# A change to a kernel

A Trainium2 kernel in raw Bass. Each change is traced through the code before it is run; then its result is given, and at the end why.

## The inputs

From the reference program:

~~~python
D_MODEL = 2048
BATCH = 1
SEQ = 256
DEPTH = 1
N_MEM = 256
NORM_EPS = 1e-6
SSD_WIDTH = D_MODEL // 2
SSD_HEAD_DIM = 64
SSD_HEADS = SSD_WIDTH // SSD_HEAD_DIM
SSD_GROUPS = 2
SSD_HEADS_PER_GROUP = SSD_HEADS // SSD_GROUPS
SSD_STATE = 128
SSD_CONV = 4
SSD_CHUNK = 128
SSD_CONV_DIM = SSD_WIDTH + 2 * SSD_GROUPS * SSD_STATE
SSD_IN = SSD_WIDTH + SSD_CONV_DIM + SSD_HEADS
RWKV_WIDTH = D_MODEL - SSD_WIDTH
RWKV_HEAD_DIM = 64
RWKV_HEADS = RWKV_WIDTH // RWKV_HEAD_DIM
RWKV_DECAY_RANK = 96
RWKV_AAA_RANK = 96
RWKV_GATE_RANK = 256
RWKV_IN = 3 * RWKV_WIDTH + RWKV_DECAY_RANK + RWKV_AAA_RANK + RWKV_GATE_RANK
RWKV_LN_EPS = 64e-5
MIX_WIDTH = SSD_WIDTH + RWKV_WIDTH
D_IN = SSD_IN + RWKV_IN
XATTN_HEADS = 4
XATTN_HEAD_DIM = D_MODEL // XATTN_HEADS
D_FF = 4 * D_MODEL
GRID_W = 64
CTX_LEN = 256
D_MIX = D_MODEL
HEAD_DIM = 128
NA_WIDTH = D_MIX // 2
NA_HEADS = NA_WIDTH // HEAD_DIM
NA_KH = 8
NA_KW = 16
FN_WIDTH = D_MIX // 4
FN_GROUPS = 4
HY_ORDER = 2
HY_BANDS = 16
def setup_inputs(seed=0):
    out = dict(first_inputs(seed))
    for name, value in second_inputs(seed + 1).items():
        if name != "x":
            out[name + "_2"] = value
    return out
def setup_inputs(seed=0):
    import zlib
    import numpy as np
    out = dict(_drawn_inputs(seed))
    spreads = {}
    factors = {'norm_mix_g': 2.709,
     'ssd_conv_b': 6.753,
     'ssd_norm_g': 4.999,
     'rwkv_w2': 7.308,
     'rwkv_a0': 4.184,
     'rwkv_k_k': 4.581,
     'rwkv_k_a': 3.123,
     'rwkv_ln_w': 8.0,
     'rwkv_ln_b': 8.0,
     'norm_x_g': 8.0,
     'norm_mem_g': 8.0,
     'norm_ffn_g': 3.398,
     'final_norm_g': 2.852,
     'norm1_g_2': 8.0,
     'norm2_g_2': 21.844,
     'na_rpb_2': 64.0,
     'hy_conv_b_2': 40.078,
     'hy_b1_2': 7.274,
     'hy_b2_2': 8.0,
     'hy_freq_2': 8.0,
     'hy_bias_2': 8.0,
     'mix_norm_g_2': 35.392,
     'ffn_conv_b_2': 24.304,
     'final_norm_g_2': 20.679}
    for name, (base, spread) in spreads.items():
        noise = np.random.default_rng([zlib.crc32(name.encode()), seed]).standard_normal(out[name].shape)
        drawn = base * np.exp(spread * noise) if base else spread * noise
        out[name] = jnp.asarray(drawn.astype(out[name].dtype))
    for name, factor in factors.items():
        out[name] = (out[name] * factor).astype(out[name].dtype)
    return out
~~~

## The kernel

This version passes the check below. Parts that the changes do not touch are left out, as marked.

~~~python
from contextlib import ExitStack
from itertools import accumulate, islice
import concourse.bass as bass
from concourse import mybir
F32 = mybir.dt.float32
F32R = mybir.dt.float32r
ACT = mybir.ActivationFunctionType
ALU = mybir.AluOpType
AX_X = mybir.AxisListType.X
ADD, SUB, MUL, MAX, MIN = ALU.add, ALU.subtract, ALU.mult, ALU.max, ALU.min
P = 128
T = 256
# ... lines 13 to 35 left out
MATS = ["ident", "ones", "bones"]
MATS1 = ["cm", "l1", "t1", "t2", "t4", "t8", "t16", "t32", "strict", "incl"]
def offsets(items):
    out, at = {}, 0
# ... lines 40 to 46 left out
    def up(self, *points):
        self.n += self.by
        for point in points:
            self.points[point] = self.n
        return self.sem, self.by
    def at(self, *point):
        return self.sem, self.points.get(point[0] if len(point) == 1 else point, self.by)
    def now(self):
        return self.sem, self.n
# ... lines 56 to 110 left out
    for _ in range(n):
# ... lines 112 to 116 left out
    for _ in range(n):
# ... lines 118 to 133 left out
def bc(ap, axis, shape):
    return ap.unsqueeze(axis).to_broadcast(shape)
def build(nc, A_, out):
    top = ExitStack()
    with top:
# ... lines 139 to 144 left out
        def scope(side="left"):
            st = ExitStack()
            return st, lambda name, shape, dt=F32: st.enter_context(nc.sbuf_tensor(name, shape, dt, side=side))
        base, new = scope()
        PSUM = top.enter_context(nc.psum_tensor("psum", [P, 8, 512], F32))
# ... lines 150 to 156 left out
        MT = new("mats", [P, len(MATS) * P])
# ... lines 158 to 161 left out
        ident, ones, bones = (MT[:, i * P:(i + 1) * P] for i in range(3))
# ... lines 163 to 242 left out
        XT = new("xt", [P, 16, T])
# ... lines 244 to 301 left out
        TMA = new("tma", [P, 8, T])
        ACA = new("acca", [P, T])
        SQA = new("sqa", [P, 2, T])
        RSA = new("rsa", [P, 2, T])
# ... lines 306 to 314 left out
        def col(name, j=0, rows=P):
            return PK[0:rows, off[name] + j:off[name] + j + 1]
# ... lines 317 to 323 left out
        res, xat, ctx, ff1, sn = (Stage(count, n) for n in ("res", "xattn", "ctx", "ffn1", "norm2"))
# ... lines 325 to 329 left out
        d_xt, d_kx, d_cx, d_ms, d_df, d_fc, d_sp, d_out = (landing(n) for n in ("xt", "kx", "cx", "ms", "df", "fc", "sp", "out"))
# ... lines 331 to 397 left out
        def view(t, i):
            _, m, n = chunks[i]
# ... lines 400 to 402 left out
        def final(name):
# ... lines 404 to 410 left out
        def product_done(e, name):
            e.wait_ge(*mm.at("chunk", final(name)))
# ... lines 413 to 457 left out
        def gemm_p(e, blocks, pairs, need, starts=None, carry=None):
            for bi, (g, c0, n, ids) in enumerate(blocks):
                at = starts(n) if starts else [128 * j for j in range(n // 128)]
                for ci, (i, k0, m) in enumerate(ids):
# ... lines 462 to 468 left out
                    for j, s in enumerate(at):
                        for r, (XH, XL) in enumerate(pairs):
                            q = j * len(pairs) + r
                            o = tile_of(g, q)
                            for kk in range(m):
                                k = k0 + kk
                                last = i == ids[-1][0] and kk == m - 1
                                e.matmul(o, w_hi[:, kk, s:s + 128], XH[:, k, :], start=k == 0 and q % 2 == 0, stop=False,
                                         skip_group_check=True)
# ... lines 478 to 518 left out
        def gemm_tok_p(e, blocks, lhs, need):
            for bi, (g, c0, n, ids) in enumerate(blocks):
                for i, k0, m in ids:
# ... lines 522 to 527 left out
                    for r, (XH, XL, sl) in enumerate(lhs):
                        o = tok_tile(g, r, n)
                        for kk in range(m):
                            k = k0 + kk
                            last = i == ids[-1][0] and kk == m - 1
                            e.matmul(o, XH[:, k, sl], w_hi[:, kk, 0:n], start=k == 0 and r * n % 512 == 0, stop=False,
                                     skip_group_check=True)
# ... lines 535 to 557 left out
        def ada_first_a(e):
            for g in range(4):
                e.dma_start(X0[:, 4 * g:4 * g + 4, :], A_["x"][:, 4 * g:4 * g + 4, :]).then_inc(*d_x0[g].up("all"))
            e.dma_start(MT[:, :], A_["mats"]).then_inc(*d_mt.up("all"))
# ... lines 562 to 565 left out
        def ada_first_v(e):
            e.wait_ge(*d_mt.at("all"))
            e.reduce_max(CB[:, :], ident.rearrange("p (c r) -> p r c", r=32)[:, 0:2, :], AX_X).then_inc(*ada.v.up("comb"))
# ... lines 569 to 610 left out
        def modulation_v(e, n):
            e.wait_ge(*ada.p.at("mod", n))
            e.tensor_tensor(MOD[:, 4 * n:4 * n + 4, :], PSUM[:, ada_bank(n), 0:8].rearrange("p (n c) -> p n c", c=2),
                            bc(cols_of("ada_b", 4 * n, 4), 2, [P, 4, 2]), ADD).then_inc(*ada.v.up(("mod", n)))
# ... lines 615 to 622 left out
        def rows_v(e, n, ci, ids):
# ... lines 624 to 636 left out
            if ci == 7:
                e.wait_ge(*ada.v.now())
                e.tensor_tensor(a[:, 0, :], a[:, 0, :], a[:, 1, :], ADD).then_inc(*ada.v.up(("acc", n)))
# ... lines 640 to 651 left out
        def gather_p(e, n, acc):
            e.wait_ge(*ada.v.at("acc", n))
# ... lines 654 to 656 left out
        def mod_p(e, name, acc, weight=None):
# ... lines 658 to 666 left out
        def norm_a(e, s, src, tmp, rs, n_eps, H, gain=None, shift=None, need=None):
# ... lines 668 to 677 left out
            e.wait_ge(*s.p.at("ss"))
            e.activation(rs, PSUM[:, 4, 0:T], ACT.Sqrt, bias=col("eps6"), scale=1.0 / 2048).then_inc(*s.a.up("rt"))
            yield
            yield from normed_a(e, s, tmp, H, gain, shift)
        def normed_a(e, s, tmp, H, gain, shift):
            for g in range(4):
# ... lines 684 to 687 left out
                e.wait_ge(*s.v.at("scaled", g))
# ... lines 689 to 712 left out
        def norm_p(e, s, tmp, need=None):
# ... lines 714 to 722 left out
            x.then_inc(*s.p.up("ss"))
# ... lines 724 to 730 left out
        def norm_v(e, s, src, tmp, rs, H, L, gain, shift, free=None, gains=None):
# ... lines 732 to 737 left out
            e.wait_ge(*s.a.at("rt"))
            e.reciprocal(rs, rs).then_inc(*s.v.up("rs"))
# ... lines 740 to 744 left out
        def normed_v(e, s, src, tmp, rs, H, L, gain, shift):
# ... lines 746 to 749 left out
            for g in range(4):
# ... lines 751 to 758 left out
                x.then_inc(*s.v.up(("scaled", g)))
# ... lines 760 to 766 left out
        def sums_a(e, s, src, tmp, rs, rc=None, weight=None):
# ... lines 768 to 775 left out
            e.wait_ge(*s.p.at("ss"))
# ... lines 777 to 779 left out
            x.then_inc(*s.a.up("rt"))
# ... lines 781 to 787 left out
        def sums_p(e, s, tmp, column=False, weight=None):
# ... lines 789 to 796 left out
            x.then_inc(*s.p.up("ss"))
            yield weight
        def sums_v(e, s, rs, rc=None, weight=None):
            yield from idle(7, weight)
            e.wait_ge(*s.a.at("rt"))
# ... lines 802 to 804 left out
            x.then_inc(*s.v.up("rs"))
# ... lines 806 to 842 left out
        def spectrum_p(e):
            d = [HD[:, i, :] for i in range(3)]
            yield
            for layer, (wt, rhs) in enumerate(((FW1, ZT[:, :]), (FW2, d[2]))):
                if layer == 0:
                    e.wait_ge(*d_h1.at("all"))
                    e.wait_ge(*fn.a.at("rt"))
# ... lines 850 to 927 left out
        def ssd_evac_v(e, g, q, t, what):
            e.wait_ge(*mm.at("tile", g, q))
            if t == 0:
                e.wait_ge(*fn.v.at("rs"))
# ... lines 932 to 949 left out
        def ssd_v(e):
# ... lines 951 to 983 left out
            for c in range(2):
# ... lines 985 to 987 left out
                e.tensor_tensor(XD[:, c, :].rearrange("p (h d) -> p h d", d=64),
                                PSUM[:, 4 + 2 * c:6 + 2 * c, :].rearrange("p b (h d) -> p (b h) d", d=64),
                                bc(DTT[:, c, :], 2, [P, 16, 64]), MUL).then_inc(*ssd.v.up(("xd", c)))
                yield
            for c in range(2):
# ... lines 993 to 998 left out
                for b in range(4, 8):
                    h4 = slice(4 * b - 16, 4 * b - 12)
                    e.tensor_tensor(E[:, h4, :], csb[:, h4, :], bc(CST[:, c, h4], 2, [P, 4, P]), SUB).then_inc(*ssd.v.up(("seg", c, b)))
# ... lines 1002 to 1010 left out
                if c == 0:
                    e.wait_ge(*ssd.a.at("de"))
                    e.tensor_tensor(XE.rearrange("p (h d) -> p h d", d=64), XD[:, 0, :].rearrange("p (h d) -> p h d", d=64),
                                    bc(DE[:, 0, :], 2, [P, 16, 64]), MUL).then_inc(*ssd.v.up("xe"))
# ... lines 1015 to 1039 left out
            for g in range(2):
                yield
                e.wait_ge(*ssd.a.at("rg", g))
                e.reciprocal(RGS[:, g, :], RGS[:, g, :]).then_inc(*ssd.v.up())
# ... lines 1044 to 1050 left out
        def ssd_a(e):
            for n, j in enumerate(CONV):
                e.wait_ge(*ssd.v.at("conv", n))
                e.activation(XB[:, j, 3:T + 3], AC[:, j % 2, :], ACT.Silu, bias=col("conv_b", j)).then_inc(*ssd.a.up(("xs", n)))
# ... lines 1055 to 1058 left out
            e.activation(d[1], d[1], ACT.Exp, scale=-1.0).then_inc(*ssd.a.up())
            yield
            e.wait_ge(*ssd.a.now())
            e.activation(d[1], d[1], ACT.Ln, bias=col("one", rows=16)).then_inc(*ssd.a.up("ln"))
# ... lines 1063 to 1104 left out
            for g in range(2):
                e.wait_ge(*ssd.p.at("ss", g))
                e.activation(RGS[:, g, :], PSUM[:, 4 + g, 0:T], ACT.Sqrt, bias=col("eps6"), scale=1.0 / 512).then_inc(*ssd.a.up(("rg", g)))
# ... lines 1108 to 1113 left out
        def ssd_p(e):
# ... lines 1115 to 1189 left out
            for g in range(2):
# ... lines 1191 to 1193 left out
                x.then_inc(*ssd.p.up(("ss", g)))
# ... lines 1195 to 1234 left out
        def mixing_g(e):
            e.tensor_tensor(M1C[:, 1:10, 0:64], M1C[:, 1:10, 0:64], M1C[:, 1:10, 64:128], ADD).then_inc(*rw.g.up())
            e.tensor_tensor(M1C[:, 0, 0:64], ident[:, 0:64], ident[:, 64:128], ADD).then_inc(*rw.g.up("masks"))
# ... lines 1238 to 1242 left out
        def half_g(e, hf):
# ... lines 1244 to 1255 left out
            e.wait_ge(*rw.v.at("rt", hf))
# ... lines 1257 to 1281 left out
            if hf:
                e.wait_ge(*rw.p.at("s3", 1))
                e.dma_start(XT[:, :, :], A_["x"]).then_inc(*d_xt.up("all"))
            yield f"half{hf}"
        def pair_g(e, hf, tq):
# ... lines 1287 to 1301 left out
            e.tensor_tensor(EP[:, tq, :].rearrange("p (j c) -> p j c", c=64), bc(mask["eye"], 1, [P, 4, 64]),
                            bc(PCE[:, :, 1 + tq], 2, [P, 4, 64]), MUL).then_inc(*rw.g.up(("ep", *t.key)))
# ... lines 1304 to 1315 left out
        def half_v(e, hf):
# ... lines 1317 to 1336 left out
            e.wait_ge(*rw.a.at("rt", hf))
# ... lines 1338 to 1342 left out
            e.reciprocal(RN[:, 0, :], RN[:, 0, :]).then_inc(*rw.v.up(("rn", hf)))
            e.wait_ge(*rw.v.at("pce", hf))
            e.tensor_tensor(RT[:, :, :], RT[:, :, :], rr, MUL).then_inc(*rw.v.up(("rt", hf)))
# ... lines 1346 to 1375 left out
            e.reciprocal(IC[:, 0, :], IC[:, 0, :]).then_inc(*rw.v.up(("sd", hf)))
# ... lines 1377 to 1389 left out
        def pair_v(e, hf, tq):
# ... lines 1391 to 1405 left out
            e.tensor_tensor(by24(t.XT), both_banks(tq, 1), m24("t1"), MUL).then_inc(*rw.v.up())
            e.tensor_tensor(by24(t.MK), both_banks(tq, 0), m24("incl"), MUL).then_inc(*rw.v.up(("mk", *t.key)))
            e.wait_ge(rw.v.sem, rw.v.n - 1)
            e.tensor_tensor(by8(t.XT), by8(t.XT), m8("eye"), ADD).then_inc(*rw.v.up(("xt", *t.key, 1)))
            yield 0.5
            for s in LEVELS:
# ... lines 1412 to 1414 left out
                e.tensor_tensor(t.XT, t.XT, PSUM[:, t.b0, :], ADD).then_inc(*rw.v.up(("xt", *t.key, s)))
# ... lines 1416 to 1433 left out
        def half_a(e, hf):
# ... lines 1435 to 1462 left out
            e.activation(RT[:, :, :], CC[:, :, :], ACT.Exp).then_inc(*rw.a.up(("rt", hf)))
            e.activation(CC[:, :, :], CC[:, :, :], ACT.Exp, scale=-1.0).then_inc(*rw.a.up(("ec", hf)))
            yield 0.5
            e.wait_ge(*rw.p.at("n2", hf))
            e.activation(RN[:, 0, :], PSUM[:, 4, 0:T], ACT.Sqrt).then_inc(*rw.a.up(("rn", hf)))
# ... lines 1468 to 1471 left out
            for j in range(4):
                x = e.activation(U(p0 + j), U(p0 + j), ACT.Copy, scale=col("r_k", p0 + j))
# ... lines 1474 to 1484 left out
            e.activation(IC[:, 0, :], PSUM[:, 6, 0:T], ACT.Sqrt, bias=col("eps64"), scale=1.0 / 64).then_inc(*rw.a.up(("sd", hf)))
            yield
            e.wait_ge(*rw.v.at("normed", hf))
            for j in range(4):
                x = e.activation(LD[:, j, :], LD[:, j, :], ACT.Identity, scale=col("ln_w", p0 + j), bias=col("ln_b", p0 + j))
# ... lines 1490 to 1529 left out
        def to_heads(e, bank, src, what):
            for half in range(2):
                if half:
                    e.wait_ge(*rw.p.at(what, "left"))
                for j in (half, 2 + half):
                    r = slice(32 * j, 32 * j + 32)
                    for q in range(2):
                        at = 32 * j + 16 * q
                        x = e.matmul(PSUM[64 * q:64 * q + 64, bank + j // 2, T * half:T * half + T], ident[r, at:at + 1].to_broadcast([32, 64]),
# ... lines 1539 to 1625 left out
        def pair_p(e, hf, tq):
# ... lines 1627 to 1630 left out
            def turned(b, src, name, swapped=False):
                for j in range(4):
                    if swapped and j % 2:
                        for c in range(2):
                            ts = slice(128 * tq + 64 * c, 128 * tq + 64 * c + 64)
                            x = e.matmul(PSUM[64 - 64 * c:128 - 64 * c, b, 128 * j:128 * j + 128], src[:, j, ts], ident, start=True,
                                         stop=True)
                    else:
                        x = e.transpose(PSUM[:, b, 128 * j:128 * j + 128], src[:, j, tsl], ident)
# ... lines 1640 to 1650 left out
            def one(b, h, c, left, left_at, right, right_at, at, rows, out):
# ... lines 1652 to 1654 left out
            def by_parity(half, left, left_at, right, right_at, rows, out):
                for i in range(4):
                    for b, j in ((0, i // 2 * 2), (1, i // 2 * 2 + 1)):
                        q = i % 2
                        for c in range(2):
                            x = one(b0 + b, 2 * j + q, c, left, left_at, right, right_at, T * half + 128 * q + 64 * (j // 2), rows, out)
                return x
            def step_xt(h):
                for c in range(2):
                    x = one(b0, h, c, t.Z, slot, t.XT, slot, slot(h), 1, 1)
                return x
            def step_x(h):
                for c in range(2):
                    x = one(b1, h, c, t.XT, slot, t.Z, slot, slot(h), 1, 0)
                return x
            def outer(half, terms, chunks_of):
                for n, (left, left_at, right, right_at) in enumerate(terms):
                    for h in range(8):
                        q, j = h % 2, h // 2
                        for c in chunks_of:
                            x = e.matmul(PSUM[64 * q:64 * q + 64, b0 + c, T * half + 64 * j:T * half + 64 * j + 64],
                                         cell(left, c, left_at(h)), cell(right, c, right_at(h)), stop=n == len(terms) - 1,
                                         start=len(terms) == 1 or half == 0 and n == 0 and j == 0, skip_group_check=True)
# ... lines 1678 to 1734 left out
            by_parity(0, t.XT, slot, t.A, natural, 1, 0)
            by_parity(1, t.XT, slot, t.LV, slot, 1, 0).then_inc(*rw.p.up(("qw", *key)))
# ... lines 1737 to 1755 left out
        def xv_evac_a(e, g, r, bi, n, what):
# ... lines 1757 to 1759 left out
            e.activation(stage(u), tok_tile(g, r, n), ACT.Copy, scale=RC2[:, 2 * r:2 * r + 1]).then_inc(*ev_a.up((what, g)))
# ... lines 1761 to 1772 left out
        def add_v(e, name, g, q, t, what, scale=None):
            e.wait_ge(*mm.at("tile", g, q))
            for n, half in enumerate((second_of(g, q), first_of(g, q))):
                if n:
                    e.wait_ge(*ev_v.now())
                if scale is None:
                    x = e.tensor_tensor(XT[:, t, :], half, XT[:, t, :], ADD)
                else:
                    x = e.scalar_tensor_tensor(XT[:, t, :], half, scale(t), XT[:, t, :], MUL, ADD)
                x.then_inc(*(ev_v.up((what, g), ("x", name, t)) if n else ev_v.up()))
        def first_part_v(e, g, q, t, what):
            e.wait_ge(*mm.at("tile", g, q))
            e.scalar_tensor_tensor(XT[:, t, :], tile_of(g, q), MOD[:, 32 + t, 0:1], XT[:, t, :], MUL, ADD).then_inc(*ev_v.up((what, g)))
        def squares_a(e, name, t, acc, sq, key, gain=None):
            e.wait_ge(*ev_v.at("x", name, t))
            if t > 2:
                e.wait_ge(*res.g.at(key, name, t - 2))
            e.activation(acc if t == 0 else sq[:, t % 2, :], XT[:, t, :], ACT.Square,
                         scale=1.0 if gain is None else gain(t)).then_inc(*res.a.up((key, name, t)))
        def squares_g(e, name, t, acc, sq, key):
            if t:
                e.wait_ge(*res.a.at(key, name, t))
                if t > 1:
                    e.wait_ge(*res.g.at(key, name, t - 1))
                e.tensor_tensor(acc, acc, sq[:, t % 2, :], ADD).then_inc(*res.g.up((key, name, t)))
        def operand_a(e, name, t, gain):
            e.activation(GH[:, t, :], XT[:, t, :], ACT.Copy, scale=col(gain, t)).then_inc(*res.a.up(("hi", name, t)))
        def operand_v(e, name, t, gain):
            e.wait_ge(*res.a.at("hi", name, t))
            e.scalar_tensor_tensor(GL[:, t, :], XT[:, t, :], col(gain, t), GH[:, t, :].bitcast(F32), MUL,
                                   SUB).then_inc(*res.v.up(("lo", name, t)))
        def next_a(e, name, t, gain):
            squares_a(e, name, t, ACC[:, :], SQ2, "acc")
            operand_a(e, name, t, gain)
# ... lines 1807 to 1819 stand in the diff
        def factor_v(e, name, rs):
            e.wait_ge(*res.a.at("rt", name))
            e.reciprocal(rs, rs).then_inc(*res.v.up(("rs", name)))
        def xhead_p(e, hd):
            for st in range(2):
                u = 2 * hd + st
                e.wait_ge(*ev_v.at("q", 4 * hd + 3))
                if u == 0:
                    e.wait_ge(*d_kx.at("all"))
                    e.wait_ge(*res.a.at("rt", "out"))
# ... lines 1830 to 1836 left out
            for st in range(2):
# ... lines 1838 to 1840 left out
                for m in range(2):
                    x = e.transpose(PSUM[:, 4 + st, 128 * m:128 * m + 128], p[:, 128 * m:128 * m + 128], ident)
# ... lines 1843 to 1853 left out
        def xhead_v(e, hd):
# ... lines 1855 to 1862 left out
            for st in range(2):
# ... lines 1864 to 1866 left out
                e.reciprocal(s[:, 3:4], s[:, 2:3]).then_inc(*xat.v.up())
# ... lines 1868 to 1876 left out
        def xhead_a(e, hd):
            if hd == 0:
                product_done(e, "out")
            for st in range(2):
# ... lines 1881 to 1885 left out
                e.activation(TM[:, u % 4, :], PSUM[:, 4 + st, 0:T], ACT.Exp, bias=s[:, 1:2], scale=XSC,
# ... lines 1887 to 1901 left out
        def q_evac_v(e, g, q, t, what):
            e.wait_ge(*ev_a.at("q", t))
            e.tensor_tensor(QT[:, t, :], first_of(g, q), QT[:, t, :], ADD).then_inc(*ev_v.up((what, g)))
            if t == 0:
                e.wait_ge(*res.v.at("rs", "out"))
# ... lines 1907 to 1911 left out
        def up_evac_v(e, i, g, q, t, what):
# ... lines 1913 to 1915 left out
            if i == 0 and t == 0:
                e.wait_ge(*res.v.at("rs", "xo"))
            e.wait_ge(*ev_v.now())
            e.scalar_tensor_tensor(r, r, 0.0, RS[:, 0, :], MAX, MUL).then_inc(*ev_v.up(("up", i, t)))
# ... lines 1920 to 1939 left out
        def both_squares_a(e, t):
            squares_a(e, "dn3", t, ACC[:, :], SQ2, "acc")
            squares_a(e, "dn3", t, AC2[:, :], TM, "acc2", lambda t: col("final_g", t))
        def both_squares_g(e, t):
            squares_g(e, "dn3", t, ACC[:, :], SQ2, "acc")
# ... lines 1945 to 1954 left out
        def inner_a(e):
            xa, xb = SQ2[:, 0, :], SQ2[:, 1, :]
            yield from idle(2)
            factor_a(e, "dn3", RS[:, 0, :])
            yield
            e.wait_ge(*inn.v.at("xa"))
            e.activation(xb, xa, ACT.Sqrt, bias=col("eps6"), scale=1.0 / 2048).then_inc(*inn.a.up("xb"))
            yield
            yield from normed_a(e, inn, TM, GH, lambda j: GS[:, 1, j:j + 1], lambda j: MOD[:, j, 0:1])
            for _ in range(4):
                yield
        def inner_v(e):
            rx, xa, xb = RS[:, 0, :], SQ2[:, 0, :], SQ2[:, 1, :]
            yield from idle(2)
            factor_v(e, "dn3", rx)
            yield
            e.wait_ge(*res.v.now())
            e.tensor_tensor(xa, rx, rx, MUL).then_inc(*inn.v.up())
            e.wait_ge(*inn.v.now())
            e.wait_ge(*res.p.at("ss", "acc2", "dn3"))
            e.tensor_tensor(xa, xa, PSUM[:, 5, 0:T], MUL).then_inc(*inn.v.up("xa"))
            e.wait_ge(*inn.a.at("xb"))
            e.reciprocal(xb, xb).then_inc(*inn.v.up())
# ... lines 1978 to 1982 left out
            yield from normed_v(e, inn, XT, TM, RS[:, 1, :], GH, GL, None, True)
            for j in range(16):
                x = e.scalar_tensor_tensor(XT[:, j, :], XT[:, j, :], col("final_g", j), rx, MUL, MUL)
# ... lines 1986 to 2002 left out
        def na_g(e, h):
# ... lines 2004 to 2008 left out
            e.dma_start(BI[:, h % 2, :, :], A_["bias"][h].rearrange("(a p) t -> p a t", p=P)).then_inc(*d_bi[h % 2].up(("head", h)))
# ... lines 2010 to 2012 left out
            e.tensor_tensor(BI[:, h % 2, :, :], BI[:, h % 2, :, :], MS[:, :, :], ADD).then_inc(*nat.g.up(("bias", h)))
            for _ in range(8):
# ... lines 2015 to 2030 left out
        def na_turn_p(e, u):
# ... lines 2032 to 2034 left out
            for k in range(4):
                x = e.transpose(PSUM[:, 5, 128 * k:128 * k + 128], weights_of(u)[:, 128 * k:128 * k + 128], ident)
# ... lines 2037 to 2055 left out
        def na_score_v(e, u):
# ... lines 2057 to 2062 left out
            e.wait_ge(*nat.g.at("bias", h))
# ... lines 2064 to 2068 left out
        def na_share_v(e, u):
            p, s = weights_of(u), SM6[:, u % 8, :]
            e.wait_ge(*nat.a.at("e", u))
            e.reciprocal(s[:, 3:4], s[:, 2:3]).then_inc(*nat.v.up())
# ... lines 2073 to 2089 left out
        def na_exp_a(e, u):
            p, s = weights_of(u), SM6[:, u % 8, :]
            e.wait_ge(*nat.v.at("m", u))
            e.activation(p, p, ACT.Exp, bias=s[:, 1:2], accum_out=s[:, 2:3]).then_inc(*nat.a.up(("e", u)))
# ... lines 2094 to 2152 left out
        def group_a(e, a_, b_, n, bank):
            for k in range(a_, b_, 4):
# ... lines 2155 to 2160 left out
                if k:
                    e.wait_ge(*mgd.p.at("ss", k - 4))
                e.activation(TMX[:, :, :], Y2[:, k:k + 4, :], ACT.Square).then_inc(*mgd.a.up(("sq", k)))
                yield
            e.wait_ge(*mgd.p.at("ss", b_ - 4))
            if a_:
                e.wait_ge(*mgd.v.at("scaled", a_ - 4))
            e.activation(RG[:, :], PSUM[:, bank, 0:T], ACT.Sqrt, bias=col("eps6"), scale=1.0 / n).then_inc(*mgd.a.up(("rt", a_)))
            yield
        def group_p(e, a_, b_, n, bank):
            for k in range(a_, b_, 4):
                yield
                e.wait_ge(*mgd.a.at("sq", k))
                for j in range(4):
                    x = e.matmul(PSUM[:, bank, 0:T], ones, TMX[:, j, :], start=k == a_ and j == 0, stop=k + j == b_ - 1)
                x.then_inc(*mgd.p.up(("ss", k)))
            yield
        def group_v(e, a_, b_, n, bank):
            for k in range(a_, b_, 4):
                yield
            e.wait_ge(*mgd.a.at("rt", a_))
            e.reciprocal(RG[:, :], RG[:, :]).then_inc(*mgd.v.up())
            e.wait_ge(*mgd.v.now())
            for k in range(a_, b_, 4):
                for j in range(k, k + 4):
                    x = e.scalar_tensor_tensor(Y2[:, j, :], Y2[:, j, :], col("mix_g", j), RG[:, :], MUL, MUL)
                x.then_inc(*mgd.v.up(("scaled", k)))
            yield
        def merged_high(e, k):
            if k < 8:
                e.wait_ge(*mm.at("chunk", PL["fh"][-1][3][k // 2 + 1][0]))
            e.wait_ge(*mgd.v.at("scaled", k))
# ... lines 2193 to 2207 left out
        def conv_a(e, a_, b_):
            for j in range(a_, b_):
                e.wait_ge(*hyn.v.at("conv", j))
                e.activation(HY[:, j, 1:T + 1], CA[:, j % 2, :], ACT.Identity, bias=col("hy_cb", j)).then_inc(*hyn.a.up(("conv", j)))
# ... lines 2212 to 2239 left out
        def hyena_a(e):
            yield from conv_a(e, 8, 12)
            for o in range(2):
# ... lines 2243 to 2246 left out
                for _ in range(7):
# ... lines 2248 to 2262 left out
        def hyena_p(e):
            yield from idle(4)
            for o in range(2):
# ... lines 2266 to 2269 left out
                for tq in range(2):
                    for j in range(4):
                        x = e.transpose(PSUM[:, 4 + tq, 128 * j:128 * j + 128], HY[:, j, 1 + 128 * tq:129 + 128 * tq], ident)
# ... lines 2273 to 2292 left out
        def shift2(j):
            return MOD[:, 48 + j, 0:1]
        def gain2(j):
            return GS[:, 2, j:j + 1]
        def tmp2(g):
# ... lines 2298 to 2304 stand in the diff
            for g in range(1, 4):
                t = tmp2(g)
                e.wait_ge(*sn.v.at("scaled", g))
                for j in range(4):
                    x = e.activation(t[:, j, :], t[:, j, :], ACT.Identity, bias=shift2(4 * g + j), scale=gain2(4 * g + j))
                x.then_inc(*sn.a.up(("shifted", g)))
                e.wait_ge(*sn.a.now())
                e.activation(GH[:, 4 * g:4 * g + 4, :], t, ACT.Copy).then_inc(*sn.a.up(("hi", g)))
                if g < 3:
                    hi_to(e, reach(i0 + g - 1, 3))
# ... lines 2315 to 2321 stand in the diff
                                       SUB).then_inc(*sn.v.up(("lo1", j)))
# ... lines 2323 to 2335 stand in the diff
            low_one(0)
            one(2)
            low_one(1)
            one(3)
            four(1)
            low_one(2)
# ... lines 2342 to 2381 left out
        def gate_post_a(e, i, t):
# ... lines 2383 to 2386 left out
            e.activation(GA[:, t, :], CV[:, t % 2, :], ACT.Gelu_apprx_tanh, bias=col("ff_cb", gt)).then_inc(*ff2.a.up(("gelu", gt)))
# ... lines 2388 to 2402 left out
        def uu_post_a(e, i, t):
            gt = 11 * i + t
            if t == 0 and i:
                product_done(e, f"dd{i - 1}")
            e.wait_ge(*ev_v.at("u", gt))
            e.activation(FH[:, t, :], UB[:, t % 4, :], ACT.Copy).then_inc(*ff2.a.up(("hi", gt)))
# ... lines 2409 to 2412 left out
        def sync(e):
            e.dma_start(PK[:, :], A_["pack"]).then_inc(*d_pk.up("all"))
            for i in range(len(chunks)):
                j = i - NR
                if j in summed:
                    e.wait_ge(*ada.v.at("sum", j))
# ... lines 2419 to 2427 stand in the diff
            side.beside(gemm_p(e, PL["in_ssd"], [(HH, HL)], lambda e, k: e.wait_ge(*fn.v.at("lo", k // 4))), RSPEC)
            side.rest()
            e.wait_ge(*spt.a.end())
            side = Side(ssd_p(e), then(psum_of_ssd_read, e), sums_p(e, mem, TM2, True), idle(12))
            side.beside(gemm_p(e, PL["in_rwkv"], [(HH, HL)], lambda e, k: None, lambda n: [0, 96] if n == 224 else [0, 128]), 1.25)
# ... lines 2433 to 2448 left out
            for b in range(4):
                side.beside(gemm_wide_p(e, PL["xq"][2 * b:2 * b + 2], GX, lambda e, k: None if b else e.wait_ge(*res.v.at("lo", "out", k)),
                                        (lambda e, ci: ci == 3 and factor_p(e, "out", ACC[:, :])) if b == 0 else None), 1.4)
# ... lines 2452 to 2454 left out
            for _ in gemm_wide_p(e, PL["xo"][2:], HX, lambda e, k: None):
                pass
            side = Side(idle(6), norm_p(e, ctx, TM, lambda e: e.wait_ge(*res.a.at("rt", "xo"))))
            extra = mod_p(e, "ada2", ACM, WA)
            for i in range(4):
# ... lines 2460 to 2462 left out
                side.beside(weave(gemm_wide_p(e, PL[f"up{i}"], GX, lambda e, k: None if i else e.wait_ge(*res.v.at("lo", "xo", k)),
                                              (lambda e, ci: ci == 3 and factor_p(e, "xo", ACC[:, :])) if i == 0 else None),
# ... lines 2465 to 2469 left out
            def inner_sums(e, ci):
                if ci == 1:
                    factor_p(e, "dn3", ACC[:, :])
                    factor_p(e, "dn3", AC2[:, :], 5, "acc2")
# ... lines 2474 to 2496 left out
            e.wait_ge(*mgd.a.at("rt", 0))
            side = Side(alternate(rest(), hyena_p(e)), group_p(e, 12, 16, 512, 4), idle(1))
            side.beside(gemm_p(e, PL["outa"], [(GH, GL)], lambda e, k: e.wait_ge(*mgd.v.at("lo", 4 * (k // 4)))), RHY)
            e.wait_ge(*fou.a.at("y", 3))
            e.wait_ge(*mgd.a.at("rt", 8))
            product = gemm_wide_p(e, PL["outb"], GX[:, 8:16, :], lambda e, k: e.wait_ge(*mgd.v.at("lo", 8 + 4 * (k // 4))))
# ... lines 2503 to 2509 stand in the diff
                    pass
                for _ in gemm_wide_p(e, PL[f"uu{i}"], GX, lambda e, k: None):
# ... lines 2512 to 2518 stand in the diff
                lo_to(e, g)
                x_low(e, g)
            side = Side(then(ada_first_v, e), sums_v(e, fn, RS1[:, :], None, 0.3), then(fn.ended, e), spectrum_v(e))
            side.beside(stream(e, lo_to, 2, PL["in_ssd"], ssd_evac_v, None, lambda e, ci: ci < 2 and x_low(e, 2 + ci)), RSPEC)
            side.rest()
# ... lines 2524 to 2543 left out
            def out_carry(e, ci):
                if ci < 2:
                    operand_v(e, "out", 14 + ci, "norm_x_g")
                if ci == 3:
                    factor_v(e, "out", RS[:, 0, :])
# ... lines 2549 to 2559 left out
            for _ in stream(e, lo_to, 2, PL["xo"][2:], lambda e, g, q, t, what: add_v(e, "xo", g, q, 4 + t, what),
                            lambda e, t: operand_v(e, "xo", 4 + t, "norm_ffn_g"), xo_first):
                pass
            def xo_carry(e, ci):
                if ci < 2:
                    operand_v(e, "xo", 14 + ci, "norm_ffn_g")
                if ci == 3:
                    factor_v(e, "xo", RS[:, 0, :])
# ... lines 2568 to 2607 left out
            product = stream(e, lo_to, 2, PL["outb"],
                             lambda e, g, q, t, what: add_v(e, "out2", g, q, t, what, lambda t: MOD[:, 32 + t, 0:1]))
            side.beside(part(product, 2), RHY)
            side.rest()
            mod_gain(e, 2, "norm2_g", 64, 0).then_inc(*sn.v.up("gain"))
# ... lines 2613 to 2616 left out
            for i in range(4):
                for _ in stream(e, lo_to, 2, PL[f"ga{i}"], lambda e, g, q, t, what: gate_evac_v(e, i, g, q, t, what),
                                lambda e, t: gate_post_v(e, i, t)):
                    pass
                for _ in stream(e, lo_to, 2, PL[f"uu{i}"], lambda e, g, q, t, what: uu_evac_v(e, i, g, q, t, what),
                                lambda e, t: uu_post_v(e, i, t), lambda e, ci: ci < 1 and gate_post_v(e, i, 10)):
                    pass
                for _ in stream(e, lo_to, 2, PL[f"dd{i}"],
# ... lines 2625 to 2636 stand in the diff
            for g in range(4):
                hi_to(e, min(g, 2))
                x_high(e, g)
            side = Side(idle(1), sums_a(e, fn, X0, TM1, RS1[:, :], None, 0.3), then(fn.ended, e), spectrum_a(e))
            side.beside(stream(e, hi_to, 3, PL["in_ssd"], None, gate_a), RSPEC)
            side.rest()
# ... lines 2643 to 2663 left out
            def out_carry(e, ci):
                if ci < 2:
                    next_a(e, "out", 14 + ci, "norm_x_g")
                if ci == 3:
                    factor_a(e, "out", RS[:, 0, :])
# ... lines 2669 to 2676 left out
            for _ in stream(e, hi_to, 3, PL["xo"][2:], None, lambda e, t: next_a(e, "xo", 4 + t, "norm_ffn_g"),
                            lambda e, ci: ci < 4 and next_a(e, "xo", ci, "norm_ffn_g")):
                pass
            def xo_carry(e, ci):
                if ci < 2:
                    next_a(e, "xo", 14 + ci, "norm_ffn_g")
                if ci == 3:
                    factor_a(e, "xo", RS[:, 0, :])
            side = Side(idle(6), norm_a(e, ctx, CX, TM, RS[:, 1, :], "eps6", CH, lambda j: GS[:, 0, j:j + 1],
# ... lines 2686 to 2732 left out
            product = stream(e, hi_to, 3, PL["outb"], None, lambda e, t: squares_a(e, "out2", t, ACA[:, :], SQA, "acc"))
            side.beside(part(product, 2), RHY)
            side.rest()
            mgd.ended(e)
            hyn.ended(e)
            fou.ended(e)
            made(product)
            for t in range(13, 16):
# ... lines 2741 to 2746 stand in the diff
                    pass
                for _ in stream(e, hi_to, 3, PL[f"uu{i}"], lambda e, g, q, t, what: uu_evac_a(e, i, g, q, t, what), lambda e, t: uu_post_a(e, i, t),
# ... lines 2749 to 2760 stand in the diff
            load_filters(e)
            sums_g(e, fn, TM1)
            fn.ended(e)
            spectrum_g(e)
            spt.ended(e)
            e.wait_ge(*d_spec.at("all"))
# ... lines 2767 to 2785 left out
            for t in range(16):
                squares_g(e, "out", t, ACC[:, :], SQ2, "acc")
            for t in range(16):
                squares_g(e, "xo", t, ACC[:, :], SQ2, "acc")
            xat.ended(e)
            e.dma_start(CX[:, :, :], A_["ctx"]).then_inc(*d_cx.up("all"))
            for _ in norm_g(e, ctx, TM):
# ... lines 2793 to 2798 left out
            for h in range(8):
                for _ in na_g(e, h):
# ... lines 2801 to 2805 left out
            for _ in hyena_g(e):
                pass
            mgd.ended(e)
            hyn.ended(e)
            fou.ended(e)
            e.memset(GP[:, :, 0:1], 0.0).then_inc(*fills.up())
# ... lines 2812 to 2819 stand in the diff
            c.restart()
        with nc.Block() as block:
            @block.sync
            def _(e):
                sync(e)
            @block.tensor
            def _(e):
                tensor(e)
            @block.vector
            def _(e):
                vector(e)
            @block.scalar
            def _(e):
                scalar(e)
            @block.gpsimd
            def _(e):
                gpsimd(e)
def _layout(inp):
# ... lines 2838 to 2852 left out
    one = np.ones((128, 1), f)
    parts = {
# ... lines 2855 to 2863 left out
        "hy_bias": tiles(a["hy_bias_2"][0]), "final_g2": cols(a["final_norm_g_2"]), "hy_b1": padded(a["hy_b1_2"]),
        "hy_b2": padded(a["hy_b2_2"]), "hy_freq": padded(a["hy_freq_2"]), "one": one, "eps6": one * f(1e-6),
        "eps64": one * f(64e-5), "zero": np.zeros((128, 1), f),
    }
    d = {"pack": np.concatenate([parts[n] for n, _ in COLS], axis=1)}
    i = np.arange(128)
    r, c = i[:, None], i[None, :]
    d["mats"] = np.concatenate([np.eye(128), np.ones((128, 128)), (r // 64 == c // 64)], axis=1).astype(f)
# ... lines 2872 to 2915 left out
    d["bias"] = np.ascontiguousarray(a["na_rpb_2"][0][:, dr, dc])
# ... lines 2917 to 2935 left out
~~~

## The check

Each version is built for the chip and then run in the instruction-level simulator with its race detector on. The run must end, and the outputs must be finite and agree with the reference within bounds. A version can fail by a data race, a semaphore race, a deadlock, NaN or inf, wrong values, a read of memory that it has not written, or a refusal by the build. The simulator fills memory that was never written with NaN and refuses most reads of bytes that still belong to an earlier tile. The race detector takes semaphore waits and drains, with what follows from them, as order. Queue order serves between TensorE's matmuls and transposes, except in the row-tile case below; on another engine it does not order a compute instruction's write after an earlier compute instruction's read, whatever the distance. It also counts as data races, when nothing orders them, two engines on one PSUM bank and 32-partition quadrant, reads included; two matmuls from different row tiles of one tiling mode into one bank and quadrant; and two Pool instructions in which different Q7 cores both read or both write the same 16 partitions, the cores being counted from each operand's start partition. A wait on an engine's compute instruction covers its earlier compute instructions. Most reads of SBUF or PSUM bytes last written under another tensor's name are refused, padding included.

## Change 1, to the kernel above

~~~diff
--- before.py
+++ after.py
@@ -1807,13 +1807,30 @@
         def factor_p(e, name, acc, bank=4, key="acc"):
             e.wait_ge(*res.g.at(key, name, 15))
             e.matmul(PSUM[:, bank, 0:T], ones, acc, start=True, stop=True).then_inc(*res.p.up(("ss", key, name)))
-        def last_factor_p(e, name):
+        def token_factor_p(e, name, warm):
             e.wait_ge(*res.g.at("acc", name, 13))
-            e.matmul(PSUM[:, 4, 0:T], ones, ACA[:, :], start=True, stop=False)
+            for r in range(2):
+                e.matmul(PSUM[:, 4, 2 * r:2 * r + 2], ACA[:, 128 * r:128 * r + 128], ones[:, 0:2], start=r == 0, stop=False,
+                         skip_group_check=True)
             for t in (14, 15):
                 e.wait_ge(*res.a.at("acc", name, t))
-                x = e.matmul(PSUM[:, 4, 0:T], ones, SQA[:, t % 2, :], start=False, stop=t == 15)
+                for r in range(2):
+                    x = e.matmul(PSUM[:, 4, 2 * r:2 * r + 2], SQA[:, t % 2, 128 * r:128 * r + 128], ones[:, 0:2], start=False,
+                                 stop=t == 15, skip_group_check=True)
             x.then_inc(*res.p.up(("ss", "acc", name)))
+            e.wait_ge(*res.v.at("rs", name))
+            for r in range(2):
+                x = e.transpose(PSUM[:, 5, 128 * r:128 * r + 128], RSA[:, 1, 2 * r:2 * r + 1].to_broadcast([P, P]), ident)
+            x.then_inc(*res.p.up(("spread", name)))
+            for _ in range(warm):
+                e.matmul(PSUM[:, 6, 0:T], ones, MT[:, 0:T], start=True, stop=True)
+        def token_factor_a(e, name):
+            e.wait_ge(*res.p.at("ss", "acc", name))
+            e.activation(RSA[:, 1, 0:4], PSUM[:, 4, 0:4], ACT.Sqrt, bias=col("eps6"), scale=1.0 / 2048).then_inc(*res.a.up(("rt", name)))
+        def token_factor_v(e, name):
+            e.wait_ge(*res.a.at("rt", name))
+            e.reciprocal(RSA[:, 1, 0:4], RSA[:, 1, 0:4]).then_inc(*res.v.up(("rs", name)))
+            e.wait_ge(*res.p.at("spread", name))
         def factor_a(e, name, rs):
             e.wait_ge(*res.p.at("ss", "acc", name))
             e.activation(rs, PSUM[:, 4, 0:T], ACT.Sqrt, bias=col("eps6"), scale=1.0 / 2048).then_inc(*res.a.up(("rt", name)))
@@ -2298,7 +2315,7 @@
             return TMA[:, 4 * (g % 2):4 * (g % 2) + 4, :]
         def second_a(e, hi_to):
             i0 = PL["ga0"][0][3][0][0]
-            factor_a(e, "out2", RSA[:, 0, :])
+            token_factor_a(e, "out2")
             for j in range(4):
                 e.wait_ge(*sn.v.at("t", j))
                 e.activation(GH[:, j, :], TMA[:, j, :], ACT.Identity, bias=shift2(j)).then_inc(*sn.a.up(("h", j)))
@@ -2315,7 +2332,7 @@
         def second_v(e, lo_to):
             i0 = PL["ga0"][0][3][0][0]
             def one(j):
-                e.scalar_tensor_tensor(TMA[:, j, :], XT[:, j, :], gain2(j), RSA[:, 0, :], MUL, MUL).then_inc(*sn.v.up(("t", j)))
+                e.scalar_tensor_tensor(TMA[:, j, :], XT[:, j, :], gain2(j), PSUM[:, 5, 0:T], MUL, MUL).then_inc(*sn.v.up(("t", j)))
             def low_one(j):
                 e.wait_ge(*sn.a.at("h", j))
                 e.scalar_tensor_tensor(GL[:, j, :], TMA[:, j, :], shift2(j), GH[:, j, :].bitcast(F32), ADD,
@@ -2323,13 +2340,12 @@
             def four(g):
                 if g > 1:
                     e.wait_ge(*(sn.v.at("lo1", 3) if g == 2 else sn.v.at("lo", g - 2)))
-                e.tensor_tensor(tmp2(g), XT[:, 4 * g:4 * g + 4, :], bc(RSA[:, 0, :], 1, [P, 4, T]), MUL).then_inc(*sn.v.up(("scaled", g)))
+                e.tensor_tensor(tmp2(g), XT[:, 4 * g:4 * g + 4, :], bc(PSUM[:, 5, 0:T], 1, [P, 4, T]), MUL).then_inc(*sn.v.up(("scaled", g)))
             def low_four(g):
                 e.wait_ge(*sn.a.at("hi", g))
                 e.tensor_tensor(GL[:, 4 * g:4 * g + 4, :], tmp2(g), GH[:, 4 * g:4 * g + 4, :].bitcast(F32),
                                 SUB).then_inc(*sn.v.up(("lo", g)))
-            factor_v(e, "out2", RSA[:, 0, :])
-            e.wait_ge(*res.v.now())
+            token_factor_v(e, "out2")
             product_done(e, "outb")
             one(0)
             one(1)
@@ -2419,9 +2435,9 @@
                 elif j >= 0:
                     e.wait_ge(*mm.at("chunk", j))
                 e.dma_start(raw(i), chunks[i][0]).then_inc(*w_in[i % NR].up())
-            for j in range(3, 16, 4):
-                e.wait_ge(*sn.v.at("final", j))
-                e.dma_start(out[:, j - 3:j + 1, :], XT[:, j - 3:j + 1, :]).then_inc(*d_out.up())
+            for g in (0, 2, 1, 3):
+                e.wait_ge(*(sn.g if g == 1 else sn.v).at("final", g))
+                e.dma_start(out[:, 4 * g:4 * g + 4, :], XT[:, 4 * g:4 * g + 4, :]).then_inc(*d_out.up())
             e.wait_ge(*d_out.end())
         def tensor(e):
             side = Side(then(lambda e: e.wait_ge(*d_mt.at("all")), e), sums_p(e, fn, TM1, False, 0.3), idle(1), spectrum_p(e))
@@ -2503,7 +2519,7 @@
             side.beside(part(product, 2), RHY)
             side.rest()
             made(product)
-            last_factor_p(e, "out2")
+            token_factor_p(e, "out2", 3)
             for i in range(4):
                 for _ in gemm_wide_p(e, PL[f"ga{i}"], GX, lambda e, k: None if i else e.wait_ge(*(sn.v.at("lo1", k) if k < 4 else sn.v.at("lo", k // 4))),
                                      None, i == 0):
@@ -2512,7 +2528,7 @@
                     pass
                 for _ in gemm_wide_p(e, PL[f"dd{i}"], FX, lambda e, k: e.wait_ge(*ff2.v.at("lo", 11 * i + k))):
                     pass
-            factor_p(e, "dd3", ACA[:, :])
+            token_factor_p(e, "dd3", 0)
         def vector(e):
             lo_to = Ahead(split_lo)
             for g in range(2):
@@ -2625,12 +2641,11 @@
                                 lambda e, g, q, t, what: add_v(e, f"dd{i}", g, q, t, what, lambda t: MOD[:, 80 + t, 0:1]), None,
                                 lambda e, ci: ci < 1 and uu_post_v(e, i, 10)):
                     pass
-            factor_v(e, "dd3", RSA[:, 0, :])
-            e.wait_ge(*res.v.now())
-            for j in range(16):
-                x = e.scalar_tensor_tensor(XT[:, j, :], XT[:, j, :], col("final_g2", j), RSA[:, 0, :], MUL, MUL)
-                if j % 4 == 3:
-                    x.then_inc(*sn.v.up(("final", j)))
+            token_factor_v(e, "dd3")
+            for g in (0, 2, 3):
+                e.wait_ge(*sn.a.at("weighed", 4 * g + 3))
+                e.tensor_tensor(XT[:, 4 * g:4 * g + 4, :], XT[:, 4 * g:4 * g + 4, :], bc(PSUM[:, 5, 0:T], 1, [P, 4, T]),
+                                MUL).then_inc(*sn.v.up(("final", g)))
         def scalar(e):
             ada_first_a(e)
             hi_to = Ahead(split_hi)
@@ -2741,6 +2756,16 @@
                 squares_a(e, "out2", t, ACA[:, :], SQA, "acc")
             e.wait_ge(*sn.v.at("gain"))
             second_a(e, hi_to)
+            def weighed_a(e, t):
+                e.activation(XT[:, t, :], XT[:, t, :], ACT.Copy, scale=col("final_g2", t)).then_inc(*sn.a.up(("weighed", t)))
+            def last_post_a(e, t):
+                squares_a(e, "dd3", t, ACA[:, :], SQA, "acc")
+                weighed_a(e, t)
+            def last_carry_a(e, i, ci):
+                if ci == 0:
+                    uu_post_a(e, i, 10)
+                if i == 3 and ci == 1:
+                    e.activation(RSA[:, 1, 4:5], col("one"), ACT.Sqrt)
             for i in range(4):
                 for _ in stream(e, hi_to, 3, PL[f"ga{i}"], lambda e, g, q, t, what: gate_evac_a(e, i, g, q, t, what),
                                 lambda e, t: gate_post_a(e, i, t)):
@@ -2749,12 +2774,16 @@
                                 lambda e, ci: ci < 1 and gate_post_a(e, i, 10)):
                     pass
                 for _ in stream(e, hi_to, 3, PL[f"dd{i}"], None,
-                                (lambda e, t: squares_a(e, "dd3", t, ACA[:, :], SQA, "acc")) if i == 3 else None,
-                                lambda e, ci: ci < 1 and uu_post_a(e, i, 10)):
+                                (lambda e, t: last_post_a(e, t)) if i == 3 else None,
+                                lambda e, ci: last_carry_a(e, i, ci)):
                     pass
             for t in range(14, 16):
                 squares_a(e, "dd3", t, ACA[:, :], SQA, "acc")
-            factor_a(e, "dd3", RSA[:, 0, :])
+            weighed_a(e, 14)
+            token_factor_a(e, "dd3")
+            weighed_a(e, 15)
+            e.wait_ge(*res.p.at("spread", "dd3"))
+            e.activation(RSA[:, 0, :], PSUM[:, 5, 0:T], ACT.Copy).then_inc(*sn.a.up("spread"))
         def gpsimd(e):
             ada_first_g(e)
             e.wait_ge(*d_x0[3].at("all"))
@@ -2812,8 +2841,10 @@
             e.memset(GP[:, :, T + 1:T + 2], 0.0).then_inc(*fills.up("gpad"))
             for t in range(14):
                 squares_g(e, "out2", t, ACA[:, :], SQA, "acc")
-            for t in range(16):
+            for t in range(14):
                 squares_g(e, "dd3", t, ACA[:, :], SQA, "acc")
+            e.wait_ge(*sn.a.at("spread"))
+            e.tensor_tensor(XT[:, 4:8, :], XT[:, 4:8, :], bc(RSA[:, 0, :], 1, [P, 4, T]), MUL).then_inc(*sn.g.up(("final", 1)))
         for program in (sync, tensor, vector, scalar, gpsimd):
             program(Dry())
         for c in counts:
~~~

### Trace

1. The hunks, in order.
- `token_factor_p/a/v` replace `last_factor_p`: column sums into `PSUM[:, 4, 0:4]`, Sqrt and reciprocal in `RSA[:, 1, 0:4]`, two transposes into bank 5, warm matmuls into bank 6, new point `("spread", name)` on `res.p`.
- `second_a` calls `token_factor_a(e, "out2")`.
- `one(j)` and `four(g)` read `PSUM[:, 5, 0:T]` instead of `RSA[:, 0, :]`; `token_factor_v` replaces `factor_v` and the `res.v.now()` wait.
- `sync`: output DMAs in order 0, 2, 1, 3; group 1 waits on `sn.g`.
- `tensor`: `token_factor_p` for "out2" (warm 3) and "dd3" (warm 0).
- `vector` tail: groups 0, 2, 3 of `XT` times bank 5, after `sn.a` "weighed".
- `scalar`: `weighed_a` scales `XT[:, t, :]` in place; a dummy Sqrt into `RSA[:, 1, 4:5]`; a final copy of bank 5 into `RSA[:, 0, :]`.
- `gpsimd`: "dd3" sums stop at t = 13; group 1 of `XT` times `RSA[:, 0, :]`.

2. Is the accumulation in bank 4 right with two interleaved groups? Trip r = 0 writes columns 0:2 with `start=r == 0` true; r = 1 writes columns 2:4 without start. The Trainium skill, "PSUM — Partial Sum Buffer", states that a first matmul clears the bits of the whole bank on the quadrants it writes, and a later one overwrites where the bit is clear. Both outputs span 128 partitions and disjoint columns, so r = 1 overwrites, and t = 14, 15 add. `ACA` holds t = 0..13 after `res.g.at("acc", name, 13)`; `SQA[:, 0]` and `SQA[:, 1]` hold 14 and 15. All 16 tiles are counted once.

3. Can `SQA` be overwritten early now that Pool stops at 13? t = 14 waits on `res.g` point 12, the last reader of slot 0; t = 15 waits on point 13, the last reader of slot 1. Both points are still raised by `range(14)`, and nothing asks for point 15 of "dd3" any more.

4. Does the spread give the right values? `RSA[p, 1, 2r]` is the factor of token 128r + p. Broadcast along the free axis, `in[p, f]` is that factor; transposed, `out[f, 128r + p]` is the same, so each partition of bank 5 holds tokens 0..255 in order. A broadcast TensorE operand is built elsewhere in `to_heads`, though for a matmul; for a transpose the Trainium skill does not say, which leaves some risk of refusal. `RSA[:, 1, 0:4]` is written by the Sqrt, then the reciprocal, and read after `res.v.at("rs", name)`. `one`, `four` and the tail each take one PSUM input; Pool reads only SBUF.

5. Is bank 5 free when the transposes write it? For "out2", earlier users include `na_turn_p` and `hyena_p`. TensorE has waited on `res.v` "rs", which VectorE raises after `side.rest()` and which follows the ScalarE Sqrt issued after `hyn.ended(e)`. That chain covers earlier readers on both engines. For "dd3", the "rs" wait covers the reads by `one` and `four`. Which banks `gemm_wide_p` uses, and who last read bank 6, lies in lines left out.

6. "out2" readers of bank 5: `token_factor_v` ends with `e.wait_ge(*res.p.at("spread", name))`, ordering `one(0)` and the rest after the transposes. `second_a` does not touch bank 5, so VectorE is alone on bank 5 there. The removed `res.v.now()` wait is implied, since "spread" follows "rs".

7. Is the write in `weighed_a` ordered after the Square that reads the same tile? `last_post_a(e, t)` issues `squares_a`, whose activation reads `XT[:, t, :]`, then at once `e.activation(XT[:, t, :], XT[:, t, :], ACT.Copy, ...)`. For t = 0: wait on `ev_v` ("x", "dd3", 0), Square into `ACA`, then the in-place write with no wait. For t = 7: waits on `ev_v` and on `res.g` point 5, which covers ScalarE's Square 5 only; Square 7 reads, `weighed_a` writes. `weighed_a` contains no `wait_ge`. By the rule of the check, queue order on ScalarE does not order a write after an earlier read, whatever the distance. The pair is unordered on every trip, first at t = 0.

8. The last trips. Square 14, Square 15, then `weighed_a(e, 14)`: the latest wait is on `res.g` point 13, which covers Square 13, not 14, so tile 14 is unordered too. `weighed_a(e, 15)` follows `token_factor_a`, which waits on `res.p` "ss"; that matmul waited on `res.a` point 15. Tile 15 alone is ordered.

9. The dummy `e.activation(RSA[:, 1, 4:5], col("one"), ACT.Sqrt)` writes column 4; the other users of that row touch columns 0:4. It reads `PK`, loaded at the start, and nobody reads its result.

10. Are two engines on bank 5 at the end? VectorE, after "spread" and `sn.a.at("weighed", 3)`, reads `bc(PSUM[:, 5, 0:T], ...)` for g = 0, then g = 2 after "weighed" 11 and g = 3 after "weighed" 15. ScalarE, after the same "spread", issues `e.activation(RSA[:, 0, :], PSUM[:, 5, 0:T], ACT.Copy)`, raising `sn.a` "spread". That point comes one after "weighed" 15, so no VectorE wait reaches it, and ScalarE never waits on `sn.v` "final". Both read all four quadrants of bank 5. The PSUM page states that reads against reads collide, and the check counts them. This is a second unordered pair.

11. Deadlock? TensorE waits for Pool 13, ScalarE 14 and 15, then "rs"; ScalarE reaches its Sqrt after "ss"; VectorE raises "rs" then waits "spread". Pool waits `sn.a` "spread", which follows `res.p` "spread". The chain has no cycle. Pool's group 1 is covered for "weighed" 4..7 by the later `sn.a` point, and each DMA waits on its own group's "final".

12. Weighing. Values, operands as far as the printed lines show, and wait chains hold. Two data races remain, both independent of schedule: the ScalarE write of `XT[:, t, :]` after the Square's read, met first at t = 0 during the `dd3` product, and ScalarE with VectorE on bank 5 at the end. A build refusal of the broadcast transpose is possible but not shown. The forecast is a data race on `XT`.

Verdict before the run: it fails with a data race (chance of passing: 4 in 100).

### Result

The version failed with a data race.

~~~text
PsumBankConflict: PSUM bank conflict (core 0): DVE READ(psum) and the earlier Activation READ(psum) both use PSUM bank 5, partitions 0-31, and nothing orders them: the earlier instruction is Activation instruction #1992 and engine DVE is only synchronized with Activation instructions through #1990.
Prior Instruction I-34443 : ACT Activation wait:S[s_res_pe]>=8 out=[dt.float32@rsa_set:[[512, 128], [1, 256]]] in=[dt.float32@psum_set+2560:[[4096, 128], [1, 256]], 0, 1, 0] func=ActivationFunctionType.Copy  update:S[s_norm2_act]++1
Current Instruction I-29322 : DVE TensorTensor wait:S[s_norm2_act]>=14 out=[dt.float32@xt_set:[[4096, 128], [1, 1024]]] in=[dt.float32@xt_set:[[4096, 128], [1, 1024]], dt.float32@psum_set+2560:[[4096, 128], [0, 4], [1, 256]]] op=AluOpType.mult  update:S[s_norm2_dve]++1
~~~

## Trying a fix

Step 10 found it: Activation #1992 is the `RSA[:, 0, :]` copy; the DVE TensorTensor is tail group 0, whose `sn.a` wait for 14 ("weighed" 3) misses it, leaving order only through #1990. The `XT` pairs of steps 7 and 8 get a wait too.

~~~diff
--- before.py
+++ after.py
@@ -2644,5 +2644,5 @@
             token_factor_v(e, "dd3")
             for g in (0, 2, 3):
-                e.wait_ge(*sn.a.at("weighed", 4 * g + 3))
+                e.wait_ge(*sn.a.at("spread"))
                 e.tensor_tensor(XT[:, 4 * g:4 * g + 4, :], XT[:, 4 * g:4 * g + 4, :], bc(PSUM[:, 5, 0:T], 1, [P, 4, T]),
                                 MUL).then_inc(*sn.v.up(("final", g)))
@@ -2758,4 +2758,5 @@
             second_a(e, hi_to)
             def weighed_a(e, t):
+                e.wait_ge(*res.a.at("acc", "dd3", t))
                 e.activation(XT[:, t, :], XT[:, t, :], ACT.Copy, scale=col("final_g2", t)).then_inc(*sn.a.up(("weighed", t)))
             def last_post_a(e, t):
~~~

The "spread" point follows the ScalarE copy and all weighings, so every VectorE tail read of bank 5 comes after both. Each in-place weighing now waits for its own Square. ScalarE never waits on VectorE's "final", so neither wait closes a cycle, and values stay the same. What remains is a fault hidden after the stop, such as in the Pool group or the output comparison; both look sound in the printed lines. Chance of passing: 88 in 100.

The patched version passed the check.

The pass confirms that order between the two bank 5 readers removes the conflict and that nothing further is reported; the patched version was not run on a chip. It cures the fault. It orders the whole VectorE tail after the copy. Because the copy is issued after `weighed_a(e, 15)`, groups 0 and 2 also wait for "weighed" 15, which they do not read. The wait in `weighed_a` was never tested alone, so its need is unproven.

## Why change 1 failed

Two engines may not be unordered on one bank and quadrant, reads included; the check's text says so, as does the Trainium skill, "PSUM — Partial Sum Buffer". By that page, if the two reads overlap on a chip, it raises a collision error and the readers mostly get wrong data. Before the change the tail's VectorE multiplies read `RSA[:, 0, :]` in SBUF, which kept ScalarE and VectorE from meeting there.

The trace in hindsight. Step 10 named the reported pair but ranked it second. The forecast of step 12, a data race on `XT`, did not come: the weighings precede the reported ScalarE copy in its queue, and the failing run reported none of them. Nor does the passing kernel bear out steps 7 and 8, for `half_a` reads `CC` into `RT` and then rewrites `CC` in place with no wait between. What the detector accepts there is not printed. Step 4's doubt is settled: the broadcast transpose builds. Step 5 left bank 6 to omitted lines; the patched version writes it for "out2" without report.

To carry over. When a change lets a second engine read a PSUM result that another engine already reads, check whether a wait, or a chain of waits, orders one reader after the other; a shared wait on the producer does not, and reads by two engines on one bank and quadrant collide when they overlap.
